# A change to a kernel

A Trainium2 kernel in Tile. Each change is traced through the code before it is run; then its result is given, and at the end why.

## The inputs

From the reference program:

~~~python
D_MODEL = 1024
BATCH = 1
SEQ = 512
DEPTH = 1
HEAD_DIM_A = 64
WIDTH_A = D_MODEL // 2
N_HEADS_A = WIDTH_A // HEAD_DIM_A
HEAD_DIM_B = 64
WIDTH_B = D_MODEL // 2
N_HEADS_B = WIDTH_B // HEAD_DIM_B
CONV_K = 5
CHUNK = 64
N_DIR = 2
N_GROUPS = 4
EXPERTS_PER_GROUP = 8
N_EXPERTS = N_GROUPS * EXPERTS_PER_GROUP
TOP_K = 2
D_EXPERT = D_MODEL // 4
N_MOD = 6
EPS = 1e-6
NEG_INF = -1e30
SPLIT_WIDTHS = (3 * WIDTH_A, WIDTH_A, 2 * N_DIR * N_HEADS_A,
                2 * WIDTH_B, WIDTH_B, WIDTH_B, 2 * N_DIR * N_HEADS_B, 2 * D_MODEL)
D_IN = sum(SPLIT_WIDTHS)
SPLIT_POINTS = tuple(sum(SPLIT_WIDTHS[: i + 1]) for i in range(len(SPLIT_WIDTHS) - 1))
kernel_name = "hybrid_gdn_mlstm_hiermoe_adaln"
~~~

The reference program's inputs, by name, type and shape:

~~~text
x: float32 [1, 512, 1024]
c: float32 [1, 1024]
ada_w: float32 [1, 1024, 6144]
ada_b: float32 [1, 6144]
norm_mix_g: float32 [1, 1024]
norm_ffn_g: float32 [1, 1024]
w_in: float32 [1, 1024, 6208]
gdn_conv_w: float32 [1, 5, 1536]
gdn_a_log: float32 [1, 2, 8]
gdn_dt_bias: float32 [1, 2, 8]
gdn_norm_g: float32 [1, 64]
mlstm_conv_w: float32 [1, 5, 1024]
mlstm_i_bias: float32 [1, 2, 8]
mlstm_f_bias: float32 [1, 2, 8]
mlstm_norm_g: float32 [1, 512]
w_branch_a: float32 [1, 512, 1024]
w_branch_b: float32 [1, 512, 1024]
w_out: float32 [1, 1024, 1024]
router_group: float32 [1, 1024, 4]
router_expert: float32 [1, 1024, 32]
w_gate: float32 [1, 32, 1024, 256]
w_up: float32 [1, 32, 1024, 256]
w_down: float32 [1, 32, 256, 1024]
final_norm_g: float32 [1024]
~~~

## The kernel

This version passes the check below. Parts that the changes do not touch are left out, as marked.

~~~python
from contextlib import ExitStack
from itertools import chain, islice
import concourse.bass as bass
import concourse.tile as tile
from concourse import mybir
F32 = mybir.dt.float32
F32R = mybir.dt.float32r
I32 = mybir.dt.int32
AF = mybir.ActivationFunctionType
OP = mybir.AluOpType
AX = mybir.AxisListType
PSUM = bass.MemoryType.PSUM
D, S, H, HD = 1024, 512, 8, 64
KD = D // 128
NT = S // 128
NCH = S // 64
NE, FE = 32, 256
# ... lines 18 to 63 left out
    same = (i // 64) == (j // 64)
# ... lines 65 to 87 left out
def bcast_rows(ap_tensor, offset, n, parts=128):
    return bass.AP(tensor=ap_tensor, offset=offset, ap=[[0, parts], [1, n]])
def hybrid_kernel(tc, ins, out, consts_in):
    nc = tc.nc
    ctx = ExitStack()
    with ctx:
        _body(tc, nc, ctx, ins, out, consts_in)
def _body(tc, nc, ctx, ins, out, consts_in):
    V, A, G, PE, DMA = nc.vector, nc.scalar, nc.gpsimd, nc.tensor, nc.sync
    x, w_in, ada_w = ins["x"][0], ins["w_in"][0], ins["ada_w"][0]
    pc = ctx.enter_context(tc.tile_pool(name="consts", bufs=1, side="left"))
# ... lines 99 to 105 left out
    def ps(tag, shape=None):
        uid[0] += 1
        n, b = psum["tags"][tag]
        return psum["pool"].tile([128, n], F32, name=f"ps_{tag}{uid[0]}", tag=tag, bufs=b)
# ... lines 110 to 114 left out
    def move(key, dst, src, scale=None, default="a", choices="av"):
# ... lines 116 to 130 left out
    ident = pc.tile([128, 128], F32, name="ident")
    DMA.dma_start(ident, consts_in[:, 0:128])
    cst = sm.tile([128, len(KEPT) - 1, 128], F32, name="cst")
    C = {k: cst[:, i, :] for i, k in enumerate(KEPT[1:])}
# ... lines 135 to 142 left out
    half = pc.tile([128, 16], F32, name="half")
    V.memset(half, -0.5)
    def rsqrt_small(dst, src, n):
        return G.tensor_tensor(dst, src, half[:src.shape[0], :n], op=OP.pow)
# ... lines 147 to 154 left out
    V.tensor_scalar(cT, cT, 0.5, None, op0=OP.mult)
# ... lines 156 to 164 left out
    ppr = pr.enter_context(tc.tile_pool(name="proj", bufs=1, side="right"))
# ... lines 166 to 171 left out
    s1 = st1.enter_context(tc.tile_pool(name="gtmp", bufs=1, side="right"))
# ... lines 173 to 175 left out
    p0 = st0.enter_context(tc.tile_pool(name="start", bufs=1, side="left"))
# ... lines 177 to 179 left out
    RAWP = nb("wraw", 2, 3)
    def load_w(src, n, name, first=False):
        raw = ppr.tile([128, KD, 128], F32, name=name + "_raw", tag="wraw", bufs=RAWP)
# ... lines 183 to 192 left out
    EARLY = [512, 0, 640, 128]
    early = {}
    def early_w(i):
        if i == 0:
            early[i] = load_w([(w_in[:, 2048:2080], 0, 32), (w_in[:, 4128:4160], 32, 32)], 64, "wg"), 64
        else:
            c0 = EARLY[i - 1]
            early[i] = load_w([(w_in[:, c0:c0 + 128], 0, 128)], 128, f"w{c0}", i > 1), 128
    adaw = {}
    def ada_load(q):
        adaw[q] = p0.tile([128, KD, 2, 256], F32, name=f"adaw{q}", tag="adaw", bufs=3)
        for b in range(2):
            c0 = b * D + q * 256
# ... lines 206 to 217 left out
    ss = p0.tile([128, NT], F32, name="ss")
# ... lines 219 to 238 left out
    in_order = ctx.enter_context(ExitStack())
    in_order.enter_context(tc.manual_schedule(engines={mybir.EngineType.PE}))
# ... lines 241 to 268 left out
    for nm, n in (("gdn_conv_w", 12), ("mlstm_conv_w", 8)):
# ... lines 270 to 282 left out
        if c0 in EARLY:
# ... lines 284 to 300 left out
    for i, nm in enumerate(("gdn_dt_bias", "mlstm_f_bias", "mlstm_i_bias", "gdn_a_log")):
# ... lines 302 to 315 left out
    V.tensor_scalar(bet, bet, 0.5, 0.5, op0=OP.mult, op1=OP.add)
# ... lines 317 to 319 left out
    A.activation(az, az, AF.Exp, scale=-1.0)
    ea = s1.tile([128, 16], F32, name="ea")
    A.activation(ea, bias[:, 3], AF.Exp)
    A.activation(az, az, AF.Ln, bias=1.0)
    V.scalar_tensor_tensor(zf, zf, 0.0, az, op0=OP.max, op1=OP.add)
# ... lines 325 to 361 left out
    tmp = s1.tile([128, NT, 2, 16], F32, name="yrow")
# ... lines 363 to 389 left out
    def mlstm_scalars():
        st1 = ctx.enter_context(ExitStack())
        s1 = st1.enter_context(tc.tile_pool(name="mtmp", bufs=1, side="left"))
# ... lines 393 to 395 left out
        V.tensor_tensor(aa, ii, yb, op=OP.subtract)
# ... lines 397 to 461 left out
        for _ in range(n):
# ... lines 463 to 469 left out
        A.activation(th, p, AF.Tanh, scale=0.5)
# ... lines 471 to 493 left out
        A.activation(th, ac, AF.Tanh, scale=0.5)
        sh = (lambda a: a.rearrange("p (n c) -> p n c", n=NCH)) if len(dst.shape) == 3 else (lambda a: a)
        V.scalar_tensor_tensor(dst, sh(th), 1.0, sh(ac), op0=OP.add, op1=OP.mult)
# ... lines 497 to 504 left out
    def to_scan(src, d, hp, swap):
        for hh in range(2):
            r0 = (1 - hh if swap else hh) * 64
# ... lines 508 to 526 left out
    def gdn_pair(hp):
# ... lines 528 to 533 left out
        for j, col0 in ((0, 512), (1, 0)):
            p = proj_tile(col0 + hp * 128)
            nm = f"{j}_{hp}"
# ... lines 537 to 548 left out
        A.activation(nrm, nrm, AF.Exp, scale=-0.5)
# ... lines 550 to 581 left out
    def gdn_value(hp):
        p = proj_tile(1024 + hp * 128)
        nm = f"v{hp}"
# ... lines 585 to 598 left out
        for _ in g_:
# ... lines 600 to 646 left out
    mdr = dram("mdr", [4, D])
# ... lines 648 to 655 left out
    def mod_chunk(q):
        i, c0 = q // 4, (q % 4) * 256
# ... lines 658 to 663 left out
        for h in range(2):
# ... lines 665 to 667 left out
            for k in range(4):
                kk = h * 4 + k
# ... lines 670 to 697 left out
    pb = stB.enter_context(tc.tile_pool(name="mlstm", bufs=1, side="right"))
# ... lines 699 to 701 left out
    def mlstm_pair(hp):
# ... lines 703 to 713 left out
        A.activation(to, p, AF.Tanh, scale=0.5)
# ... lines 715 to 746 left out
        tot = pb.tile([128, 2, 2, NT, 65], F32, name=f"tot{hp}", tag="tot", bufs=nb("tot", 1, 2))
# ... lines 748 to 806 left out
        hv = hb.rearrange("p t h c -> p h t c")
# ... lines 808 to 825 left out
        V.scalar_tensor_tensor(to, to, 1.0, p, op0=OP.add, op1=OP.mult)
# ... lines 827 to 903 left out
    def scan():
        px_ = stC.enter_context(tc.tile_pool(name="scan", bufs=1, side="left"))
        z = None
        for s in range(NCH):
# ... lines 908 to 915 left out
            for hh in range(2):
                s_ = halves[hh]
                for d in range(2):
                    both(f"zv{s}{hh}{d}", z[s_, hh, d], vp[s_, :, ch[d]],
                         bes[s_, s, d].unsqueeze(2).to_broadcast([64, 4, 64]), OP.mult, "g")
# ... lines 921 to 927 left out
            if s < NCH - 1:
                vs = px_.tile([128, 2, 4, 64], F32, name=f"vs{s}", tag="vs", bufs=nb("vs", 1, 2))
                V.tensor_tensor(vs, pv, eks[:, s].unsqueeze(3).to_broadcast([128, 2, 4, 64]), op=OP.mult)
# ... lines 931 to 933 left out
            if s < NCH - 1:
                p = ps("c")
                pu = p.rearrange("p (d a j) -> p d a j", d=2, a=4)
                for d in range(2):
                    for hp in range(4):
                        for hh in range(2):
                            PE.matmul(pu[halves[1 - hh], d, hp], kst[halves[hh], hp, ch[d]], vs[halves[hh], d, hp],
                                      start=True, stop=True)
                nz = px_.tile([128, 2, 2, 4, 64], F32, name=f"z{s + 1}", tag="z", bufs=2)
                for hh in range(2):
                    s_ = halves[1 - hh]
                    if s:
                        both(f"nz{s}{hh}", nz[s_, hh], z[s_, hh], egw[s_, s].unsqueeze(3).to_broadcast([64, 2, 4, 64]),
                             OP.mult, "g")
                        V.tensor_tensor(nz[s_, hh], nz[s_, hh], pu[s_], op=OP.add)
                    else:
                        move(f"nz{s}{hh}", nz[s_, hh], pu[s_])
# ... lines 951 to 968 left out
    for i in range(2):
        DMA.dma_start(grw[0:4, i * 64:i * 64 + 64], bass.AP(tensor=ins["gdn_norm_g"].tensor,
                      offset=ins["gdn_norm_g"].offset, ap=[[0, 4], [1, 64]]))
    DMA.dma_start(grw[4:8], ins["mlstm_norm_g"].rearrange("a (k p) -> (a k) p", p=128))
    p = ps("m")
    PE.transpose(p[:, :8], grw, C["ident"][:8, :8])
    V.tensor_scalar(gcol, p[:, :8], 0.5, None, op0=OP.mult)
    def branch_operand(i, src):
        move(f"bh{i}", brT[i // 4][0][:, i % 4], src, gcol[:, i:i + 1])
        V.scalar_tensor_tensor(brT[i // 4][1][:, i % 4], src, gcol[:, i:i + 1], brT[i // 4][0][:, i % 4].bitcast(F32),
                               op0=OP.mult, op1=OP.subtract)
    def branch_out(w, i0, j2, fin):
        raw = ppr.tile([128, 4, 256], F32, name=f"br{i0}_{j2}_raw", tag="wraw", bufs=RAWP)
        hi = ppr.tile([128, 4, 256], F32R, name=f"br{i0}_{j2}_hi", tag="whi", bufs=nb("whi", 2, 3))
        lo = ppr.tile([128, 4, 256], F32R, name=f"br{i0}_{j2}_lo", tag="wlo", bufs=nb("wlo", 2, 3))
        DMA.dma_start(raw, w[:, j2 * 256:j2 * 256 + 256].rearrange("(k p) n -> p k n", p=128))
        move(f"bwh{i0}{j2}", hi, raw, choices="avg")
        both(f"bwl{i0}{j2}", lo, raw, hi.bitcast(F32), OP.subtract, "g")
        x0, x1 = brT[i0 // 4]
        for jj in range(2):
            c = slice(jj * 128, jj * 128 + 128)
# ... lines 990 to 994 left out
            fin(j2 * 2 + jj, p)
# ... lines 996 to 999 left out
    def first_branch():
        for hp in range(4):
# ... lines 1002 to 1004 left out
            if eng(f"s2{hp}", "a", "avg") == "a":
                A.activation(s2, o, AF.Square)
# ... lines 1007 to 1009 left out
            V.tensor_reduce(r, s2, axis=AX.X, op=OP.add)
            V.tensor_scalar(r, r, 1.0 / 64, EPS, op0=OP.mult, op1=OP.add)
            rsqrt_small(r, r, NCH)
            both(f"on{hp}", o, o, r.unsqueeze(2).to_broadcast([128, NCH, 64]), OP.mult)
# ... lines 1014 to 1033 left out
    def second_branch():
        def merge(j, p):
# ... lines 1036 to 1039 left out
            both(f"yl{j}", yT[1][:, j], mg, yT[0][:, j].bitcast(F32), OP.subtract)
# ... lines 1041 to 1046 left out
    for c, n in (("p", 5), ("s", 8), ("g", 20), ("m", 28), ("d", 16)):
        for _ in range(n - ORDER_B.count(c) - ORDER_C.count(c) - (ORDER_A.count(c) if c == "g" else 0)):
            take(todo[c], 1)
    stC.close()
    stG.close()
    pE = ctx.enter_context(tc.tile_pool(name="post", bufs=1, side="left"))
    hh = [pE.tile([128, 2, D], F32, name=f"h1{j}", tag="h1", bufs=2) for j in range(2)]
    h1 = [hh[t // 2][:, t % 2] for t in range(NT)]
    low = ctx.enter_context(tc.tile_pool(name="low", bufs=1, side="left"))
    LOW = {"la": 2}
    LOWQ = ("la", "la", "lb", "lc")
    stY = ctx.enter_context(ExitStack())
    pya = stY.enter_context(tc.tile_pool(name="yacc", bufs=1, side="left"))
    yacc = [h1[j // 2][:, j % 2 * S:j % 2 * S + S] for j in range(KD)]
    stBr = ctx.enter_context(ExitStack())
# ... lines 1062 to 1066 left out
    for c in "mgfd":
        while take(todo[c], 1):
            pass
    stBr.close()
    mod_rows()
    stB.close()
    stM.close()
    pY = stY.enter_context(tc.tile_pool(name="ytile", bufs=1, side="left"))
    yT = [pY.tile([128, KD, S], F32R, name=f"yT{i}") for i in range(2)]
    modb = pY.tile([128, D], F32, name="modb")
    DMA.dma_start(modb, bass.AP(tensor=mdr.tensor, offset=mdr.offset + 2 * D, ap=[[0, 128], [1, D]]))
    pO = stY.enter_context(tc.tile_pool(name="outw", bufs=1, side="left"))
    def load_out():
        raws = []
        for q in range(4):
            raw = low.tile([128, 2, 512], F32, name=f"wor{q}", tag=LOWQ[q], bufs=LOW.get(LOWQ[q], 1))
            DMA.dma_start(raw, ins["w_out"][0][q * 256:q * 256 + 256, 0:512]
                          .rearrange("(k p) n -> p k n", p=128))
            raws.append(raw)
        return raws
    def out_weights(raws):
        w = []
        for q, raw in enumerate(raws):
            hi = pO.tile([128, 2, 512], F32R, name=f"woh{q}", tag="woh", bufs=4)
            lo = pO.tile([128, 2, 512], F32R, name=f"wol{q}", tag="wol", bufs=4)
            move(f"woh{q}", hi, raw, choices="avg")
            both(f"wol{q}", lo, raw, hi.bitcast(F32), OP.subtract, "g")
            w.append((hi, lo))
        return w
    for _ in chain(operands(), second_branch()):
        pass
    wo = [out_weights(load_out())]
    for t in range(NT):
        DMA.dma_start(h1[t], x[t * 128:t * 128 + 128])
# ... lines 1101 to 1107 stand in the diff
    stW = ctx.enter_context(ExitStack())
    pw = stW.enter_context(tc.tile_pool(name="expw", bufs=1, side="right"))
    RAW = 9
    EXTRA = 4
    def weight_tile(nm):
        return pw.tile([128, 2048], F32, name="wr" + nm, tag="wraw", bufs=RAW)
    def load_part(r, e, c):
        if c == 2:
            DMA.dma_start(r.rearrange("p (e k n) -> p e k n", e=1, k=2), ins["w_down"][0, e].rearrange("e (k p) n -> p e k n", p=128))
        else:
            for b, nm in enumerate(("w_gate", "w_up")):
                DMA.dma_start(r[:, b * 1024:b * 1024 + 1024], ins[nm][0, e]
                              .rearrange("e (p k) n -> p (e k n)", p=128)[:, c * 1024:c * 1024 + 1024])
    WTS = {}
    h1d = dram("h1d", [S, D])
    order = []
    for e in range(NE + 1):
        order += ([(e, 0), (e, 1)] if e < NE else []) + [(e - 1, 2)] * (e > 0)
    PLACES = RAW + EXTRA + 3
    which = {}
    def slot(nm, i):
        j = i % PLACES
        if j < RAW:
            return weight_tile(nm)
        pool, tag, n = ((pwx, "wx", EXTRA) if j < RAW + EXTRA else (pE, "h1", 2) if j < PLACES - 1 else (pw3, "w3", 1))
        return pool.tile([128, 2048], F32, name="wr" + nm, tag=tag, bufs=n)
    def load_ahead(limit):
        while len(WTS) < min(limit, len(order)):
            i = len(WTS)
            e, c = order[i]
            WTS[e, c] = slot(f"{e}_{c}", i)
            if e >= FIXED and e not in which:
                which[e] = nc.values_load(eid[0:1, e:e + 1], engines=[mybir.EngineType.SP], min_val=0, max_val=NE - 1,
                                          skip_runtime_bounds_check_because="a permutation of the experts")
            load_part(WTS[e, c], slice(e, e + 1) if e < FIXED else bass.ds(which[e], 1), c)
    def kept(shape, name, dt=F32):
        return pk.tile(shape, dt, name=name)
    iot = kept([128, 256], "iot")
    G.iota(iot, pattern=[[1, 256]], base=0, channel_multiplier=0, allow_small_or_imprecise_dtypes=True)
    slots = kept([128, 8], "slots")
    zero = kept([128, 32], "zero")
    V.memset(zero, 0.0)
    acol = kept([128, 2, KD], "acol")
    DMA.dma_start(acol, mdr[0:2].rearrange("i (p k) -> p i k", p=128))
    ss = kept([128, NT], "ss2")
    e12 = kept([128, NT, 2, 4, 8], "e12")
    cnt = kept([128, NT, 32], "cnt")
    base = kept([128, NT, 32], "base")
    local = kept([128, NT, 32], "local")
    eid = kept([128, 32], "eid", I32)
    colsp = kept([128, 32, 2 * NT], "colsp", I32)
    G.memset(colsp[0:1], 0)
    cols = kept([128, 32, 2 * NT], "cols", I32)
# ... lines 1161 to 1166 left out
    cslot, oslot = (kept([128, 32], nm) for nm in ("cslot", "oslot"))
    stR = ctx.enter_context(ExitStack())
    prt = stR.enter_context(tc.tile_pool(name="route", bufs=1, side="right"))
    stT = ctx.enter_context(ExitStack())
    prl = stT.enter_context(tc.tile_pool(name="logits", bufs=1, side="right"))
    rw = prl.tile([128, KD, 36], F32, name="rw")
# ... lines 1173 to 1175 left out
    DMA.dma_start(mrows, mdr[0:2].rearrange("i (k p) -> (i k) p", p=128))
    more_consts(prt, ROUTE)()
    V.tensor_copy(slots, C["slots"][:, 0:8])
    wraw = []
    for q in range(2):
        r = weight_tile(f"o{q}").rearrange("p (k n) -> p k n", k=4)
# ... lines 1182 to 1185 left out
    PE.transpose(p[:, :16], mrows, C["ident"][:16, :16])
    mcol = prl.tile([128, 2, KD], F32, name="mcol")
    V.tensor_copy(mcol.rearrange("p i k -> p (i k)"), p[:, :16])
    rws = prl.tile([128, KD, 36], F32, name="rws")
    V.tensor_tensor(rws, rw, mcol[:, 1].unsqueeze(2).to_broadcast([128, KD, 36]), op=OP.mult)
    rwt = prl.tile([128, 36], F32, name="rwt")
    V.tensor_reduce(rwt, rws.rearrange("p k n -> p n k"), axis=AX.X, op=OP.add)
    V.tensor_tensor(rw, rw, mcol[:, 0].unsqueeze(2).to_broadcast([128, KD, 36]), op=OP.mult)
# ... lines 1194 to 1201 left out
    V.tensor_scalar(rev, iot[:, 0:32], -1.0, 64.0, op0=OP.mult, op1=OP.add)
    V.tensor_scalar(modb, modb, 0.5, None, op0=OP.mult)
    pcnt = ps("m")
    trir, onesr = (prt.tile([128, 128], F32R, name=nm) for nm in ("trir", "onesr"))
    A.activation(trir, C["tri128s1"], AF.Copy)
    A.activation(onesr, C["ones"], AF.Copy)
    gmx = prt.tile([128, NT], F32, name="gmx")
    def logits_in(t, c):
        hT = prl.tile([128, 4, 128], F32, name=f"hT{t}{c}", tag="hT", bufs=2)
        p = ps("c")
        for k in range(4):
            PE.transpose(p[:, k * 128:(k + 1) * 128], h1[t][:, (c * 4 + k) * 128:(c * 4 + k + 1) * 128], C["ident"])
        move(f"lh{t}{c}", hT.rearrange("p k c -> p (k c)"), p)
        sq = prl.tile([128, 512], F32, name=f"sq{t}{c}", tag="sq", bufs=1)
        A.activation(sq, h1[t][:, c * 512:c * 512 + 512], AF.Square, accum_out=s2[:, c, t:t + 1])
# ... lines 1217 to 1220 left out
    def norm_scale(t):
        sc = ss[:, t:t + 1]
        V.tensor_scalar(sc, s2[:, 1, t:t + 1], s2[:, 0, t:t + 1], 1.0 / D, op0=OP.add, op1=OP.mult)
        rsqrt_small(sc, sc, 1)
    def split_x(t, pool, tags, bufs):
        xv = h1[t].rearrange("q (p k) -> q k p", k=KD)
        hi, lo = (pool.tile([128, 1024], F32R, name=f"x{i}_{t}", tag=tags[i], bufs=bufs[i])
                  .rearrange("q (k p) -> q k p", k=KD) for i in range(2))
        if t < 2:
            full = prl.tile([128, 1024], F32, name=f"xf{t}").rearrange("q (k p) -> q k p", k=KD) if t == 0 else xf[0]
            xf.append(full)
            A.activation(full, xv, AF.Copy, scale=ss[:, t:t + 1])
            A.activation(hi, full, AF.Copy)
            G.tensor_tensor(lo, full, hi.bitcast(F32), op=OP.subtract)
        else:
            A.activation(hi, xv, AF.Copy, scale=ss[:, t:t + 1])
            yield
            V.scalar_tensor_tensor(lo, xv, ss[:, t:t + 1], hi.bitcast(F32), op0=OP.mult, op1=OP.subtract)
        xs[t] = hi, lo
        yield
    def choose(t):
        def small(shape, name, dt=F32):
            return prt.tile(shape, dt, name=f"{name}_{t}", tag=name, bufs=2)
        sc = ss[:, t:t + 1]
        V.scalar_tensor_tensor(lg[:, t], lg[:, t], sc, rc, op0=OP.mult, op1=OP.add)
        yield
        V.scalar_tensor_tensor(lg[:, t], pl[:, 144 + t * 36:180 + t * 36], sc, lg[:, t], op0=OP.mult, op1=OP.add)
        yield
        gl, el = lg[:, t, 0:4], lg[:, t, 4:36]
        gq, gi, q, at = small([128, 4], "gq"), small([128, 1], "gi"), small([128, 32], "q"), small([128, 1], "at")
        V.tensor_reduce(gmx[:, t:t + 1], gl, axis=AX.X, op=OP.max)
        yield
        V.scalar_tensor_tensor(gq, gl, gmx[:, t:t + 1], rev[:, 0:4], op0=OP.is_ge, op1=OP.mult)
        yield
        V.tensor_reduce(gi, gq, axis=AX.X, op=OP.max)
# ... lines 1256 to 1258 left out
        V.tensor_tensor(el.rearrange("p (g e) -> p g e", g=4), el.rearrange("p (g e) -> p g e", g=4),
                        gq.unsqueeze(2).to_broadcast([128, 4, 8]), op=OP.add)
        yield
        o = e12[:, t].rearrange("p i g e -> p i (g e)")
        for i in range(2):
            V.tensor_reduce(m12[:, t, i:i + 1], el, axis=AX.X, op=OP.max)
            yield
            V.scalar_tensor_tensor(q, el, m12[:, t, i:i + 1], rev, op0=OP.is_ge, op1=OP.mult)
            yield
            V.tensor_reduce(at, q, axis=AX.X, op=OP.max)
            yield
            V.tensor_scalar(o[:, i], rev, at, None, op0=OP.is_equal)
# ... lines 1271 to 1277 left out
        V.tensor_tensor_scan(es[t][:, 1], es[t][:, 0].bitcast(F32), zero, 0.0, op0=OP.add, op1=OP.add)
        yield
    def run(*gens):
        for g in gens:
            for _ in g:
                pass
    def weave(main, others, n=1):
        i = 0
        for _ in main:
# ... lines 1287 to 1289 left out
        for _ in others:
            pass
    def rank(t, es):
# ... lines 1293 to 1302 left out
        V.tensor_reduce(rowf, row, axis=AX.X, op=OP.add)
# ... lines 1304 to 1318 left out
        for _ in range(lead):
# ... lines 1320 to 1327 left out
    in_order = ctx.enter_context(ExitStack())
    in_order.enter_context(tc.manual_schedule(engines={mybir.EngineType.PE, mybir.EngineType.Activation,
                                                       mybir.EngineType.DVE, mybir.EngineType.Pool}))
    hT, es, ohs, xs, parts, xf = {}, {}, {}, {}, {}, []
    def out_split(q):
        raw = wraw[q]
# ... lines 1334 to 1377 left out
    xall = pm.tile([128, KD, 2 * S + SEG], F32, name="xall")
# ... lines 1379 to 1386 left out
    def dispatch(t, engines, ready=(), part=range(4)):
        for k2, engine in zip(part, engines):
            p = ready[k2] if k2 in ready else bank(t, k2)
            for k in range(2):
                kk = 2 * k2 + k
                po, xo = p[:, k * 256:k * 256 + 256], xall[:, kk, t * 256:t * 256 + 256]
                if engine == "v":
                    V.tensor_scalar(xo, po, acol[:, 0, kk:kk + 1], acol[:, 1, kk:kk + 1], op0=OP.mult, op1=OP.add)
                else:
                    A.activation(xo, po, AF.Identity, scale=acol[:, 0, kk:kk + 1], bias=acol[:, 1, kk:kk + 1])
                yield
    pwx = stX.enter_context(tc.tile_pool(name="expw2", bufs=1, side="left"))
    load_ahead(RAW + EXTRA)
    ready = {}
    pwd = None
    def route_dispatch():
        for t in range(NT):
            yield from dispatch(t, [eng(f"di{t}{k2}", dflt, "av") for k2, dflt in enumerate(("aaav", "aava", "vava", "vava")[t])],
                                ready if t == 0 else ())
    def route_input(t):
        yield from split_x(t, *((low, ("la", "lb"), (2, 1)) if t == NT - 1 else (pwd, ("dh", "dl"), (1, 1))))
# ... lines 1408 to 1411 left out
    def route_columns():
        for t in range(2, NT):
            yield from columns(t)
    def route_ranks():
        for t in range(2, NT):
            rank(t, es[t])
            yield
    def route_counts():
        pv = pcnt[:, 0:384].rearrange("p (t e) -> p t e", t=NT)
        V.tensor_copy(cnt, pv[:, :, 32:64])
        yield
        V.scalar_tensor_tensor(base, cnt, -1.0, pv[:, :, 64:96], op0=OP.mult, op1=OP.add)
        yield
        V.scalar_tensor_tensor(cols.rearrange("p e t -> p t e")[:, 0:NT], iot[:, 0:NT].unsqueeze(2).to_broadcast([128, NT, 32]), 256.0,
                               base, op0=OP.mult, op1=OP.add)
        yield
        for t in range(NT):
            V.tensor_tensor(off[:, t + 1], off[:, t], cnt[:, t], op=OP.add)
            yield
        V.tensor_scalar(cols.rearrange("p e t -> p t e")[:, NT:], off[:, 0:NT], float(CAP), None, op0=OP.min)
# ... lines 1432 to 1434 left out
    def route_groups():
        V.tensor_tensor(ge, lg[:, :, 0:4], gmx.unsqueeze(2).to_broadcast([128, NT, 4]), op=OP.subtract)
        yield
    def route_zero():
        G.memset(xall[:, :, 2 * S:], 0.0)
# ... lines 1440 to 1443 left out
    def route_logits_in():
        nonlocal pwd
        hT[1, NT - 1] = logits_in(NT - 1, 1)
        stT.close()
        pwd = stX.enter_context(tc.tile_pool(name="expd", bufs=1, side="left"))
# ... lines 1449 to 1452 left out
    steps = {"B": route_banks(), "L": route_logits_in(), "O": route_logits_out(), "s": route_scale(),
             "c": last2, "k": cx[0], "D": route_dispatch(), "X": route_input(NT - 2), "Y": route_input(NT - 1), "r": route_ranks(), "C": choose(NT - 1),
             "K": route_columns(), "T": route_counts(), "G": route_groups(), "Z": route_zero()}
    for ch in ROUTE_ORDER:
        next(steps[ch], None)
    run(*steps.values())
    stR.close()
    stP.close()
    psum["pool"] = ctx.enter_context(tc.tile_pool(name="psum2", bufs=1, space=PSUM))
# ... lines 1462 to 1464 left out
    px = stX.enter_context(tc.tile_pool(name="expx", bufs=1, side="left"))
    gt2 = px.tile([128, 768], F32, name="gt2")
    for i, (n, w) in enumerate(((64, 512), (64, 512), (32, 256), (32, 256), (32, 256), (32, 256))):
        r, c, o = ((i, 0, i * 512) if i < 2 else (i - 2, 512, (i - 2) * 256))
        DMA.dma_start(gt2[r * n:r * n + n, c:c + w], bass.AP(tensor=mdr.tensor, offset=mdr.offset + 3 * D + o, ap=[[0, n], [1, w]]))
    ybuf = dram("ybuf", [2 * S, D])
    skip = "the tables are built on the chip from counts that add up to 2*S"
    XW = CAP + SEG
    xin = [pool.tile([128, KD, XW], F32, name=f"xin{i}", tag=tag, bufs=1)
           for i, (pool, tag) in enumerate(((low, "lc"), (pwd, "dh"), (pwd, "dl"), (low, "lb")))]
    for x_ in xin:
        G.memset(x_, 0.0)
    def expert_in(cols, xg):
        vs = nc.values_load_multi_w_load_instructions(
            cols, engines=[mybir.EngineType.Activation], min_val=0, max_val=2 * S,
            skip_runtime_bounds_check_because=skip)[1]
        for t in range(NT):
            o = slice(t * SEG, t * SEG + SEG)
            if len(vs) > NT:
                o = bass.ds(nc.s_assert_within(vs[NT + t], 0, CAP, skip_runtime_bounds_check_because="the table is bounded by CAP")
                            if t else 0, SEG)
            A.activation(xg[:, :, o], xall[:, :, bass.ds(vs[t], SEG)], AF.Copy)
    def up(p, xg, w, wide):
        for n in (64, 32)[:1 + wide]:
            for kk in range(KD):
                r = w[kk // 4].rearrange("p (b k n) -> p b k n", b=2, k=4)[:, :, kk % 4]
                f = dict(start=(kk == 0), stop=(kk == KD - 1))
                if n == 64:
                    for b in range(2):
                        PE.matmul(p[64 * b:64 * b + 64, 0:256], xg[:, kk, 0:64], r[:, b], **f)
                else:
                    for g in range(4):
                        PE.matmul(p[32 * g:32 * g + 32, 256:384], xg[:, kk, 64:96], r[:, g // 2, g % 2 * 128:g % 2 * 128 + 128], **f)
    def activate(p, nm, wide):
        n = 384 if wide else 256
        act = px.tile([64, 384], F32, name="act" + nm, tag="act", bufs=1)[:, 0:n]
        A.activation(act, p[0:64, 0:n], AF.Tanh, scale=0.5)
# ... lines 1502 to 1504 left out
    def turn(act, nm, wide):
        p = ps("m")
        n = CAP if wide else NARROW
        pv = p[:, 0:2 * n].rearrange("p (j c) -> p j c", j=2)
        i64 = C["ident"][0:64, 0:64]
# ... lines 1510 to 1513 left out
        at = px.tile([128, 2, CAP], F32, name="at" + nm, tag="at", bufs=2)[:, :, 0:n]
        A.activation(at, pv, AF.Copy)
        return at
    def down(at, w, wide):
        p = ps("d")
        for j in range(2):
            for c in range(2):
                PE.matmul(p[64 * c:64 * c + 64, 0:512], at[:, j, 0:64], w[:, j * D + c * 512:j * D + c * 512 + 512],
                          start=(j == 0), stop=(j == 1))
        for j in range(2 if wide else 0):
            for c in range(4):
                PE.matmul(p[32 * c:32 * c + 32, 512:768], at[:, j, 64:96], w[:, j * D + c * 256:j * D + c * 256 + 256],
                          start=(j == 0), stop=(j == 1))
        return p
    def gated(p, nm, wide):
        n = 768 if wide else 512
        y = low.tile([128, D], F32, name="y" + nm, tag="la", bufs=2)[:, 0:n]
        V.tensor_tensor(y, p[:, 0:n], gt2[:, 0:n], op=OP.mult)
        return y
    def write(y, ix, parts=1):
        return G.indirect_dma_start(out=ybuf.rearrange("r (a n) -> (r a) n", a=parts), out_offset=bass.IndirectOffsetOnAxis(ap=ix, axis=0),
                                    in_=y, in_offset=None, bounds_check=parts * 2 * S - 1, oob_is_err=False).ins
    def t32(nm, n=32):
        return px.tile([128, n], F32, name=nm)
    jcol, pcol = slots[:, 4:5], slots[:, 5:6]
    tot = off[:, NT]
    big = px.tile([128, NT, 32], F32, name="big")
    first = t32("first")
    idx, idxp = (px.tile([128, 2, 32], I32, name=nm) for nm in ("idx", "idxp"))
    bend, bstart = t32("bend"), t32("bstart")
    nvi = px.tile([128, 1], I32, name="nvi")
    tmp, most, num2 = t32("tmp"), t32("most"), t32("num2", 2)
    def rows_of(idx, tot, first, s=slice(0, NE)):
        for i, (n, s0) in enumerate(((64, 0), (32, 64))):
            parts = 128 // n
            V.tensor_scalar(num2[:, 0:1], pcol, float(n), None, op0=OP.is_ge)
            for j in range(2, parts):
                V.scalar_tensor_tensor(num2[:, 0:1], pcol, float(n * j), num2[:, 0:1], op0=OP.is_ge, op1=OP.add)
            V.scalar_tensor_tensor(num2[:, 1:2], num2[:, 0:1], -float(n), pcol, op0=OP.mult, op1=OP.add)
            V.tensor_scalar(num2[:, 1:2], num2[:, 1:2], float(s0), None, op0=OP.add)
            V.tensor_scalar(tmp[:, s], tot[:, s], num2[:, 1:2], 16384.0, op0=OP.is_le, op1=OP.mult)
            V.tensor_tensor(tmp[:, s], tmp[:, s], first[:, s], op=OP.add)
            V.tensor_scalar(tmp[:, s], tmp[:, s], num2[:, 1:2], float(parts), op0=OP.add, op1=OP.mult)
# ... lines 1557 to 1563 stand in the diff
        V.scalar_tensor_tensor(over, tot, float(NARROW), over, op0=OP.is_gt, op1=OP.max)
        V.tensor_tensor_scan(bstart, over, zero, 0.0, op0=OP.add, op1=OP.add)
        V.scalar_tensor_tensor(tmp, iot[:, 0:32], bstart[:, 31:32], bstart, op0=OP.add, op1=OP.subtract)
        V.scalar_tensor_tensor(rank, bstart, -1.0, tmp, op0=OP.add, op1=OP.subtract)
        V.tensor_tensor(rank, rank, over, op=OP.mult)
        V.tensor_tensor(rank, rank, tmp, op=OP.add)
        V.tensor_tensor(perm, rank.unsqueeze(1).to_broadcast([128, NE - FIXED, 32]),
# ... lines 1571 to 1576 stand in the diff
        V.tensor_reduce(dst[rows, FIXED:], prod[rows], axis=AX.X, op=OP.add)
# ... lines 1578 to 1590 stand in the diff
    rowi = kept([128, NT, 2], "rowi", I32)
    def late_tables():
        for dst, src in ((cslot, cnt), (oslot, off[:, 0:NT])):
            V.tensor_tensor(big, src, slots[:, 0:NT].unsqueeze(2).to_broadcast([128, NT, 32]), op=OP.mult)
            yield
            V.tensor_reduce(dst, big.rearrange("p t e -> p e t"), axis=AX.X, op=OP.add)
            yield
        V.tensor_tensor(big, local, base, op=OP.subtract)
        yield
        V.tensor_tensor(big, big, off[:, 0:NT], op=OP.add)
        yield
        V.tensor_tensor(big, big, first.unsqueeze(1).to_broadcast([128, NT, 32]), op=OP.add)
        yield
        e2 = e12.rearrange("p t i g e -> p t i (g e)")
        for i in range(2):
            V.tensor_tensor(e2[:, :, i], e2[:, :, i], big, op=OP.mult)
            yield
        rowf = tmp[:, 0:NT * 2]
        V.tensor_reduce(rowf, e2.rearrange("p t i e -> p (t i) e"), axis=AX.X, op=OP.add)
        yield
        V.tensor_copy(rowi.rearrange("p t i -> p (t i)"), rowf)
        yield
        A.activation(ge, ge, AF.Exp)
        yield
        V.tensor_reduce(pgr, ge, axis=AX.X, op=OP.add)
        yield
        V.tensor_tensor(e21, m12[:, :, 1], m12[:, :, 0], op=OP.subtract)
        yield
        A.activation(e21, e21, AF.Exp)
        yield
        V.reciprocal(pgr, pgr)
        yield
        V.tensor_scalar(wv[:, 0], e21, 1.0, None, op0=OP.add)
        yield
        V.reciprocal(wv[:, 0], wv[:, 0])
        yield
        V.scalar_tensor_tensor(wv[:, 0], wv[:, 0], 0.5, pgr, op0=OP.mult, op1=OP.mult)
# ... lines 1628 to 1651 stand in the diff
        V.tensor_tensor(bstart, bend, bstart, op=OP.subtract)
        yield
        V.tensor_copy(nvi, bend[:, 31:32])
        yield
    at, py, wrote = {}, {}, []
# ... lines 1657 to 1666 stand in the diff
        y = gated(py.pop(l), f"{l}", wide)
        for i, c in enumerate((slice(0, 512), slice(512, 768))[:1 + wide]):
# ... lines 1669 to 1678 stand in the diff
            pu = ps("m")
            up(pu, xin[e % 4], [WTS[e, c] for c in range(2)], e < WIDE)
            done += 2
            load_ahead(PLACES + done)
            act = activate(pu, f"{e}", e < WIDE)
            if e + 2 < NE:
                expert_in((cols if e + 2 < FIXED else colsp)[0:1, e + 2], xin[(e + 2) % 4])
            for _ in range(3):
                next(late, None)
        if b >= 0:
            py[b] = down(at[b], WTS[b, 2], b < WIDE)
            done += 1
            load_ahead(PLACES + done)
            if b >= NE - 2:
                finish(b)
        if e < NE:
# ... lines 1695 to 1701 stand in the diff
    rr = [pw.tile([128, 2048], F32, name=f"rr{t}", tag="wraw", bufs=RAW).rearrange("p (i d) -> p i d", i=2) for t in range(NT)]
# ... lines 1703 to 1771 stand in the diff
                                 in_offset=bass.IndirectOffsetOnAxis(ap=rowi[:, t, i:i + 1], axis=0))
    s4 = t32("s4", 2)
    hv = [hb[t // 2][:, t % 2] for t in range(NT)]
    ctx.enter_context(tc.manual_schedule(engines={mybir.EngineType.Activation, mybir.EngineType.DVE,
# ... lines 1776 to 1810 stand in the diff
    A.activation(r0[:, cs[1]], r1[:, cs[1]], AF.Copy, scale=sc)
    store(last, r1[:, cs[0]], cs[0])
    store(last, r0[:, cs[1]], cs[1])
_INS = ["x", "c", "ada_w", "ada_b", "norm_mix_g", "norm_ffn_g", "w_in", "gdn_conv_w", "gdn_a_log",
        "gdn_dt_bias", "gdn_norm_g", "mlstm_conv_w", "mlstm_i_bias", "mlstm_f_bias", "mlstm_norm_g",
        "w_branch_a", "w_branch_b", "w_out", "router_group", "router_expert", "w_gate", "w_up", "w_down",
        "final_norm_g"]
_OUTS = [((1, 512, 1024), "float32")]
def kernel(**inputs):
    import numpy as _np
    import concourse.bacc as _bacc
    import concourse.tile as _tile
    from concourse import mybir as _mybir
    from concourse.bass_utils import run_bass_kernel_spmd as _run
    nc = _bacc.Bacc("TRN2", target_bir_lowering=False, num_devices=1)
    arrays, args = {}, {}
    for name in _INS + ["consts"]:
        a = make_consts() if name == "consts" else _np.ascontiguousarray(inputs[name])
        arrays[f"in_{name}_dram"] = a
        args[name] = nc.dram_tensor(f"in_{name}_dram", a.shape, _mybir.dt.from_np(a.dtype), kind="ExternalInput").ap()
    shape, dtype = _OUTS[0]
    out = nc.dram_tensor("out_0_dram", shape, _mybir.dt.from_np(_np.dtype(dtype)), kind="ExternalOutput").ap()
# ... lines 1833 to 1837 left out
~~~

## The check

Each version is built for the chip and then run in the instruction-level simulator with its race detector on. The run must end, and the outputs must be finite and agree with the reference within bounds. A version can fail by a data race, a semaphore race, a deadlock, NaN or inf, wrong values, a read of memory that it has not written, or a refusal by the build. The simulator fills memory that was never written with NaN and refuses most reads of bytes that still belong to an earlier tile. Tile gives a tile its slot at its first write; tiles of one tag take their slots in the order in which the code first writes them, while other ready work may be reordered; a deadlock over slots is found when the kernel is built. The race detector takes semaphore waits and drains, with what follows from them, as order. Queue order serves between TensorE's matmuls and transposes, except in the row-tile case below; on another engine it does not order a compute instruction's write after an earlier compute instruction's read, whatever the distance. It also counts as data races, when nothing orders them, two engines on one PSUM bank and 32-partition quadrant, reads included; two matmuls from different row tiles of one tiling mode into one bank and quadrant; and two Pool instructions in which different Q7 cores both read or both write the same 16 partitions, the cores being counted from each operand's start partition. A wait on an engine's compute instruction covers its earlier compute instructions. Most reads of SBUF or PSUM bytes last written under another tensor's name are refused, padding included.

## Change 1, to the kernel above

~~~diff
--- before.py
+++ after.py
@@ -1101,7 +1101,7 @@
     pr.close()
     stS.close()
     CAP, NARROW = 96, 64
-    FIXED, WIDE = 8, 12
+    FIXED, WIDE = 6, 8
     SEG = 32
     NV = 2 * (2 * S // SEG)
     pk = ctx.enter_context(tc.tile_pool(name="routed", bufs=1, side="right"))
@@ -1557,7 +1557,7 @@
             V.tensor_scalar(idx[:, i, s], tmp[:, s], num2[:, 0:1], None, op0=OP.add)
             yield
     rank, over, perm, prod = t32("rank"), t32("over"), t32("perm", 32 * (NE - FIXED)), t32("prod", 32 * (NE - FIXED))
-    totp, firstp = t32("totp"), t32("firstp")
+    totp, firstp, totm = t32("totp"), t32("firstp"), t32("totm")
     perm, prod = (x_.rearrange("p (s e) -> p s e", e=32) for x_ in (perm, prod))
     def order_of_steps():
         V.tensor_scalar(over, iot[:, 0:32], float(FIXED), None, op0=OP.is_lt)
@@ -1571,6 +1571,20 @@
                         iot[:, FIXED:32].unsqueeze(2).to_broadcast([128, NE - FIXED, 32]), op=OP.is_equal)
         yield from permuted(tmp, iot[:, 0:32], slice(0, 1))
         V.tensor_copy(eid[0:1, FIXED:], tmp[0:1, FIXED:])
+        V.tensor_tensor_scan(first, tot, zero, 0.0, op0=OP.add, op1=OP.add)
+        V.tensor_tensor(first, first, tot, op=OP.subtract)
+    def held():
+        V.tensor_reduce(most, cnt.rearrange("p t e -> p e t"), axis=AX.X, op=OP.max)
+        yield
+        V.tensor_scalar(over, rank, float(WIDE), None, op0=OP.is_ge)
+        V.scalar_tensor_tensor(over, tot, float(NARROW), over, op0=OP.is_gt, op1=OP.mult)
+        yield
+        V.scalar_tensor_tensor(over, tot, float(CAP), over, op0=OP.is_gt, op1=OP.max)
+        V.scalar_tensor_tensor(over, most, float(SEG), over, op0=OP.is_gt, op1=OP.max)
+        yield
+        V.tensor_tensor(totm, tot, over, op=OP.mult)
+        V.tensor_tensor(totm, tot, totm, op=OP.subtract)
+        yield
     def permuted(dst, table, rows=slice(0, 128)):
         V.tensor_tensor(prod[rows], perm[rows], table[rows].unsqueeze(1).to_broadcast([rows.stop, NE - FIXED, 32]), op=OP.mult)
         yield
@@ -1578,13 +1592,15 @@
         yield
     def tables():
         one = slice(0, 1)
+        yield from held()
+        yield from rows_of(idx, totm, first)
         for t in range(NT):
             yield from permuted(tmp, base[:, t], one)
             V.tensor_scalar(colsp[one, FIXED:, t], tmp[one, FIXED:], 256.0 * t, None, op0=OP.add)
             if t:
                 yield from permuted(tmp, off[:, t], one)
                 V.tensor_scalar(colsp[one, FIXED:, NT + t], tmp[one, FIXED:], float(CAP), None, op0=OP.min)
-        yield from permuted(totp, tot)
+        yield from permuted(totp, totm)
         yield from permuted(firstp, first)
         yield from rows_of(idxp, totp, firstp, slice(FIXED, NE))
         yield from late_tables()
@@ -1628,24 +1644,12 @@
         yield
         V.tensor_tensor(wv[:, 1], wv[:, 0], e21, op=OP.mult)
         yield
-        V.tensor_reduce(most, cnt.rearrange("p t e -> p e t"), axis=AX.X, op=OP.max)
-        yield
-        V.tensor_scalar(bstart, most, float(SEG), None, op0=OP.is_gt)
-        yield
-        V.scalar_tensor_tensor(bstart, tot, float(CAP), bstart, op0=OP.is_gt, op1=OP.max)
-        yield
-        V.tensor_scalar(rank, rank, float(WIDE), None, op0=OP.is_ge)
-        yield
-        V.scalar_tensor_tensor(rank, tot, float(NARROW), rank, op0=OP.is_gt, op1=OP.mult)
-        yield
-        V.tensor_tensor(bstart, bstart, rank, op=OP.max)
-        yield
         V.tensor_scalar(bend, most, float(SEG), 1.0, op0=OP.is_gt, op1=OP.add)
         yield
         for b in range(2, 128 // SEG):
             V.scalar_tensor_tensor(bend, most, float(SEG * b), bend, op0=OP.is_gt, op1=OP.add)
             yield
-        V.tensor_tensor(bstart, bstart, bend, op=OP.mult)
+        V.tensor_tensor(bstart, over, bend, op=OP.mult)
         yield
         V.tensor_tensor_scan(bend, bstart, zero, 0.0, op0=OP.add, op1=OP.add)
         yield
@@ -1657,10 +1661,6 @@
     for i in range(2):
         expert_in(cols[0:1, i], xin[i])
     for _ in order_of_steps():
-        pass
-    V.tensor_tensor_scan(first, tot, zero, 0.0, op0=OP.add, op1=OP.add)
-    V.tensor_tensor(first, first, tot, op=OP.subtract)
-    for _ in rows_of(idx, tot, first):
         pass
     def finish(l):
         wide = l < WIDE
@@ -1669,10 +1669,81 @@
             wrote.append(write(y[:, c], (idx if l < FIXED else idxp)[:, i, l:l + 1], 2 + 2 * i))
             if len(wrote) > 1:
                 tc.declare_no_dep(wrote[-1], wrote[-2], reason="the experts' rows are disjoint, and so are an expert's slots")
+    def overflow():
+        nblk = nc.values_load(nvi[0:1, 0:1], min_val=0, max_val=NV, skip_runtime_bounds_check_because=skip)
+        with tc.For_i(0, nblk, 1) as i:
+            num = t32("num", 1)
+            V.tensor_copy(num, iot[:, bass.ds(i, 1)])
+            one = most
+            V.tensor_scalar(one, bend, num, None, op0=OP.is_le)
+            ef = t32("ef", 1)
+            V.tensor_reduce(ef, one, axis=AX.X, op=OP.add)
+            ei = px.tile([128, 1], I32, name="ei")
+            V.tensor_scalar(ei, ef, float(NE - 1), None, op0=OP.min)
+            V.tensor_scalar(one, iot[:, 0:32], ef, None, op0=OP.is_equal)
+            def of_expert(nm, table):
+                v = t32(nm, 1)
+                V.tensor_tensor(tmp, one, table, op=OP.mult)
+                V.tensor_reduce(v, tmp, axis=AX.X, op=OP.add)
+                return v
+            b0 = of_expert("b0", bstart)
+            V.tensor_tensor(b0, num, b0, op=OP.subtract)
+            V.tensor_scalar(b0, b0, float(SEG), None, op0=OP.mult)
+            jj = t32("jj", 1)
+            V.tensor_tensor(jj, jcol, b0, op=OP.add)
+            V.tensor_tensor(big, base, one.unsqueeze(1).to_broadcast([128, NT, 32]), op=OP.mult)
+            c0 = t32("c0", NT)
+            V.tensor_reduce(c0, big, axis=AX.X, op=OP.add)
+            V.scalar_tensor_tensor(c0, iot[:, 0:NT], 256.0, c0, op0=OP.mult, op1=OP.add)
+            ci = px.tile([128, NT], I32, name="ci")
+            V.tensor_scalar(ci, c0, b0, 2.0 * S, op0=OP.add, op1=OP.min)
+            ix = px.tile([128, 1], I32, name="ixv")
+            far = of_expert("far", cslot)
+            V.tensor_scalar(far, far, jj, 4096.0, op0=OP.is_le, op1=OP.mult)
+            for nm, table in (("r0", oslot), ("r1", first)):
+                V.tensor_tensor(far, far, of_expert(nm, table), op=OP.add)
+            V.tensor_tensor(ix, far, jj, op=OP.add)
+            ev = nc.values_load(ei[0:1, 0:1], engines=[mybir.EngineType.SP], min_val=0, max_val=NE - 1,
+                                skip_runtime_bounds_check_because=skip)
+            raw = [weight_tile(f"v_{c}") for c in range(3)]
+            for c in range(3):
+                load_part(raw[c], bass.ds(ev, 1), c)
+            gtv = pwx.tile([128, 2048], F32, name="gtv", tag="wx", bufs=EXTRA)[:, 0:D]
+            DMA.dma_start(gtv, bass.AP(tensor=mdr.tensor, offset=mdr.offset + 3 * D, ap=[[0, 128], [1, D]]))
+            x_in = xin[0]
+            expert_in(ci[0:1], x_in)
+            pu = ps("m")
+            for kk in range(KD):
+                r = raw[kk // 4].rearrange("p (b k n) -> p b k n", b=2, k=4)[:, :, kk % 4]
+                PE.matmul(pu.rearrange("q (b n) -> q b n", b=2), x_in[:, kk], r, start=(kk == 0), stop=(kk == KD - 1))
+            act = xin[1].rearrange("p k n -> p (k n)")[:, 0:FE]
+            A.activation(act, pu[:, 0:FE], AF.Tanh, scale=0.5)
+            V.scalar_tensor_tensor(act, act, 1.0, pu[:, 0:FE], op0=OP.add, op1=OP.mult)
+            V.tensor_tensor(act, act, pu[:, FE:2 * FE], op=OP.mult)
+            p = ps("m")
+            for j in range(2):
+                PE.matmul(p[:, j * 128:j * 128 + 128], act[:, j * 128:j * 128 + 128], C["ident"], start=True, stop=True)
+            atv = xin[1].rearrange("p k n -> p (k n)")[:, 512:768]
+            A.activation(atv, p[:, 0:256], AF.Copy)
+            p = ps("d")
+            for j in range(2):
+                for c in range(2):
+                    PE.matmul(p[:, c * 512:(c + 1) * 512], atv[:, j * 128:j * 128 + 128],
+                              raw[2][:, j * D + c * 512:j * D + (c + 1) * 512], start=(j == 0), stop=(j == 1))
+            y = low.tile([128, D], F32, name="yv", tag="la", bufs=2)
+            V.tensor_tensor(y, p, gtv, op=OP.mult)
+            write(y, ix)
     late = tables()
     done = 0
     for e in range(NE + 1):
         b, l = e - 1, e - 2
+        if e == NE - 2:
+            run(late)
+            in_order.close()
+            overflow()
+            in_order = ctx.enter_context(ExitStack())
+            in_order.enter_context(tc.manual_schedule(engines={mybir.EngineType.PE, mybir.EngineType.Activation,
+                                                               mybir.EngineType.DVE, mybir.EngineType.Pool}))
         if 0 <= l < NE - 2:
             finish(l)
         if e < NE:
@@ -1695,7 +1766,6 @@
             at[e] = turn(act, f"{e}", e < WIDE)
             for _ in range(0 if e > 8 else 2):
                 next(late, None)
-    run(late)
     in_order.close()
     fg = pw.tile([128, 2048], F32, name="fg", tag="wraw", bufs=RAW)[:, 0:D]
     DMA.dma_start(fg, bass.AP(tensor=ins["final_norm_g"].tensor, offset=ins["final_norm_g"].offset, ap=[[0, 128], [1, D]]))
@@ -1703,69 +1773,6 @@
     hb = [pw.tile([128, 2048], F32, name=f"hb{j}", tag="wraw", bufs=RAW).rearrange("p (t d) -> p t d", t=2) for j in range(2)]
     for j in range(2):
         DMA.dma_start(hb[j], h1d[j * 256:j * 256 + 256].rearrange("(t p) d -> p t d", p=128))
-    nblk = nc.values_load(nvi[0:1, 0:1], min_val=0, max_val=NV, skip_runtime_bounds_check_because=skip)
-    with tc.For_i(0, nblk, 1) as i:
-        num = t32("num", 1)
-        V.tensor_copy(num, iot[:, bass.ds(i, 1)])
-        one = most
-        V.tensor_scalar(one, bend, num, None, op0=OP.is_le)
-        ef = t32("ef", 1)
-        V.tensor_reduce(ef, one, axis=AX.X, op=OP.add)
-        ei = px.tile([128, 1], I32, name="ei")
-        V.tensor_scalar(ei, ef, float(NE - 1), None, op0=OP.min)
-        V.tensor_scalar(one, iot[:, 0:32], ef, None, op0=OP.is_equal)
-        def of_expert(nm, table):
-            v = t32(nm, 1)
-            V.tensor_tensor(tmp, one, table, op=OP.mult)
-            V.tensor_reduce(v, tmp, axis=AX.X, op=OP.add)
-            return v
-        b0 = of_expert("b0", bstart)
-        V.tensor_tensor(b0, num, b0, op=OP.subtract)
-        V.tensor_scalar(b0, b0, float(SEG), None, op0=OP.mult)
-        jj = t32("jj", 1)
-        V.tensor_tensor(jj, jcol, b0, op=OP.add)
-        V.tensor_tensor(big, base, one.unsqueeze(1).to_broadcast([128, NT, 32]), op=OP.mult)
-        c0 = t32("c0", NT)
-        V.tensor_reduce(c0, big, axis=AX.X, op=OP.add)
-        V.scalar_tensor_tensor(c0, iot[:, 0:NT], 256.0, c0, op0=OP.mult, op1=OP.add)
-        ci = px.tile([128, NT], I32, name="ci")
-        V.tensor_scalar(ci, c0, b0, 2.0 * S, op0=OP.add, op1=OP.min)
-        ix = px.tile([128, 1], I32, name="ixv")
-        far = of_expert("far", cslot)
-        V.tensor_scalar(far, far, jj, 4096.0, op0=OP.is_le, op1=OP.mult)
-        for nm, table in (("r0", oslot), ("r1", first)):
-            V.tensor_tensor(far, far, of_expert(nm, table), op=OP.add)
-        V.tensor_tensor(ix, far, jj, op=OP.add)
-        ev = nc.values_load(ei[0:1, 0:1], engines=[mybir.EngineType.SP], min_val=0, max_val=NE - 1,
-                            skip_runtime_bounds_check_because=skip)
-        raw = [weight_tile(f"v_{c}") for c in range(3)]
-        for c in range(3):
-            load_part(raw[c], bass.ds(ev, 1), c)
-        gtv = pwx.tile([128, 2048], F32, name="gtv", tag="wx", bufs=EXTRA)[:, 0:D]
-        DMA.dma_start(gtv, bass.AP(tensor=mdr.tensor, offset=mdr.offset + 3 * D, ap=[[0, 128], [1, D]]))
-        x_in = low.tile([128, KD, NT * SEG], F32, name="xgv", tag="lc", bufs=1)
-        expert_in(ci[0:1], x_in)
-        pu = ps("m")
-        for kk in range(KD):
-            r = raw[kk // 4].rearrange("p (b k n) -> p b k n", b=2, k=4)[:, :, kk % 4]
-            PE.matmul(pu.rearrange("q (b n) -> q b n", b=2), x_in[:, kk], r, start=(kk == 0), stop=(kk == KD - 1))
-        act = low.tile([128, KD, NT * SEG], F32, name="actv", tag="lb", bufs=1).rearrange("p k n -> p (k n)")[:, 0:FE]
-        A.activation(act, pu[:, 0:FE], AF.Tanh, scale=0.5)
-        V.scalar_tensor_tensor(act, act, 1.0, pu[:, 0:FE], op0=OP.add, op1=OP.mult)
-        V.tensor_tensor(act, act, pu[:, FE:2 * FE], op=OP.mult)
-        p = ps("m")
-        for j in range(2):
-            PE.matmul(p[:, j * 128:j * 128 + 128], act[:, j * 128:j * 128 + 128], C["ident"], start=True, stop=True)
-        atv = pwd.tile([128, KD, XW], F32, name="atv", tag="dh", bufs=1).rearrange("p k n -> p (k n)")[:, 0:256]
-        A.activation(atv, p[:, 0:256], AF.Copy)
-        p = ps("d")
-        for j in range(2):
-            for c in range(2):
-                PE.matmul(p[:, c * 512:(c + 1) * 512], atv[:, j * 128:j * 128 + 128],
-                          raw[2][:, j * D + c * 512:j * D + (c + 1) * 512], start=(j == 0), stop=(j == 1))
-        y = low.tile([128, D], F32, name="yv", tag="la", bufs=2)
-        V.tensor_tensor(y, p, gtv, op=OP.mult)
-        write(y, ix)
     for t in range(NT):
         for i in range(2):
             G.indirect_dma_start(out=rr[t][:, i], out_offset=None, in_=ybuf,
@@ -1776,35 +1783,37 @@
                                                   mybir.EngineType.Pool}))
     def add(t, i, c=slice(0, D)):
         V.scalar_tensor_tensor(hv[t][:, c], rr[t][:, i, c], wv[:, i, t:t + 1], hv[t][:, c], op0=OP.mult, op1=OP.add)
+    def rsqrt(sc):
+        V.tensor_tensor(sc, sc, half[:, 0:1], op=OP.pow)
     def scale(t):
         sc = ss[:, t:t + 1]
         V.tensor_scalar(sc, sc, 1.0 / D, EPS, op0=OP.mult, op1=OP.add)
-        rsqrt_small(sc, sc, 1)
+        rsqrt(sc)
     def store(t, ap, c=slice(0, D)):
         DMA.dma_start(out[0, t * 128:(t + 1) * 128, c], ap)
+    def final(t):
+        V.scalar_tensor_tensor(rr[t][:, 1], hv[t], ss[:, t:t + 1], fg, op0=OP.mult, op1=OP.mult)
+        store(t, rr[t][:, 1])
     last = NT - 1
     for t in range(last):
         add(t, 0)
+        add(t, 1)
+        A.activation(rr[t][:, 0], hv[t], AF.Square, accum_out=ss[:, t:t + 1])
         if t:
             scale(t - 1)
-            A.activation(rr[t - 1][:, 0], hv[t - 1], AF.Copy, scale=ss[:, t - 1:t])
-            G.tensor_tensor(rr[t - 1][:, 1], rr[t - 1][:, 0], fg, op=OP.mult)
-            store(t - 1, rr[t - 1][:, 1])
-        add(t, 1)
-        A.activation(rr[t][:, 0], hv[t], AF.Square, accum_out=ss[:, t:t + 1])
+            final(t - 1)
     add(last, 0)
-    scale(last - 1)
     cs = [slice(i * 512, i * 512 + 512) for i in range(2)]
     r0, r1 = rr[last][:, 0], rr[last][:, 1]
     for i, c in enumerate(cs):
         add(last, 1, c)
         A.activation(r0[:, c], hv[last][:, c], AF.Square, accum_out=s4[:, i:i + 1])
-    V.scalar_tensor_tensor(rr[last - 1][:, 1], hv[last - 1], ss[:, last - 1:last], fg, op0=OP.mult, op1=OP.mult)
-    store(last - 1, rr[last - 1][:, 1])
+    scale(last - 1)
+    final(last - 1)
     sc = ss[:, last:NT]
     V.tensor_scalar(s4[:, 0:1], s4[:, 0:1], D * EPS, None, op0=OP.add)
     V.tensor_scalar(sc, s4[:, 1:2], s4[:, 0:1], 1.0 / D, op0=OP.add, op1=OP.mult)
-    rsqrt_small(sc, sc, 1)
+    rsqrt(sc)
     for c in cs:
         V.tensor_tensor(r1[:, c], hv[last][:, c], fg[:, c], op=OP.mult)
     V.tensor_scalar(r1[:, cs[0]], r1[:, cs[0]], sc, None, op0=OP.mult)
~~~

### Trace

1. The hunks in order.
   - `FIXED, WIDE` go from 8, 12 to 6, 8; the widths of perm, prod, eid and colsp slices follow.
   - `totm` is added, 32 floats per partition.
   - The `first` scan moves into `order_of_steps`; `held()` is new and writes most, over, totm.
   - `tables()` now starts with `held()` and `rows_of(idx, totm, first)`; `totp` comes from totm.
   - `late_tables` loses the most/bstart/rank lines and takes `over` instead.
   - The `rows_of(idx, tot, first)` drained before the expert loop is removed.
   - `overflow()` holds the `For_i` block, with xin[0] and xin[1] as operands in place of low "lc", low "lb" and pwd "dh". It keeps tags "wraw", "wx", "la" and psum "m", "d".
   - At `e == NE - 2` the code runs `run(late)`, closes `in_order`, calls `overflow()` and reopens `in_order`.
   - The old `run(late)` and the old loop after the experts are removed.
   - The tail puts the pow on Vector, reorders adds and squares, and adds `final`.

2. Who writes the tables that `held()` reads? `cnt` comes from `route_counts`, `rank` from `order_of_steps`, drained before `late` is advanced, and `tot` is `off[:, NT]`. `over` is rewritten after its last use in the rank computation. `most` is written whole on the first step. Later `late_tables` reads `over` and `most`; the printed lines between do not rewrite either. `first` is written in `order_of_steps` before `rows_of` adds it. `totm` is written whole, then overwritten by `tot - totm`. These closings hold.

3. Is `idx` ready for `finish(0)`, which runs at e = 2? `held()` has 4 yields and `rows_of` has one per i, so 2. Six reach the second idx write. Closed.

4. Is `colsp` ready for expert 6, the first non-fixed one? It is read at e = 4 by `expert_in((cols if e + 2 < FIXED else colsp)...)`, placed before that expert's advances, so after e = 0..3: 20 advances.
   - Yields: held 4, rows_of 2, total 6.
   - t = 0: `permuted` yields 2, total 8. Its colsp write comes on advance 9.
   - t = 1, 2, 3: two `permuted` each, 4 yields, totals 12, 16, 20.
   - `V.tensor_scalar(colsp[one, FIXED:, NT + t], ...)` for t = 3 follows yield 20, so it runs on advance 21.
   
   The register load for expert 6 therefore precedes that write in code order. The cell still holds the 0 of `G.memset(colsp[0:1], 0)`. The fourth segment of xg would land at column 0 rather than at `min(off, CAP)`, over tokens already placed there. In the earlier version FIXED = 8 gave 30 advances against a need of 15. This is a finite wrong-value fault for expert 6, if the kernel runs at all.

5. Which operands of `overflow()` are live across it? It stands before `finish(28)`, `up(30)` and `down(29)`.
   - xin: `expert_in` for 30 wrote xin[2] at e = 28, and for 31 wrote xin[3] at e = 29. xin[0] last served `up(28)` and xin[1] `up(29)`, both earlier. x_in has XW = 128 columns, so `x_in[:, kk]` is 128 x 128. `act` takes columns 0:256 and `atv` 512:768 of 1024. No overlap.
   - psum "d": py[28] is held, since `finish(28)` comes after the loop. The bufs of "d" are in left-out lines 1462 to 1464, so that is left undecided.
   - "la": y of finish(27) is already written out by its own scatters, and those precede the loop.

6. Do the weight tags have room inside the loop? `order` gives two entries for e = 0, then three per e, so expert e's first entry has index 3e - 1. For e = 30: 89 = (30,0), 90 = (30,1), 91 = (29,2). For e = 31: 92 = (31,0), 93 = (31,1), 94 = (30,2). Then 95 = (31,2). There are 96 entries.
   `load_ahead(PLACES + done)` with PLACES = 9 + 4 + 3 = 16: `done` at the start of e = 30 is 60 + 29 = 89, and already at 80 the limit reaches 96. So all 96 tiles have had their load DMAs written before `overflow()`.
   Places, i % 16: 80..88 go to 0..8, "wraw". 89, 90, 91, 92 go to 9, 10, 11, 12, "wx". 93 and 94 go to "h1", 95 to "w3".

7. "wraw": tiles 80..88 have been consumed. 88 = (28,2), read by `down(28)` at e = 29; 86 and 87 = (29,0), (29,1), read by `up(29)`. The three `weight_tile(f"v_{c}")` can take slots 0, 1, 2. Closed.

8. "wx": the loop has `gtv = pwx.tile([128, 2048], F32, name="gtv", tag="wx", bufs=EXTRA)`, with EXTRA = 4, first written by the DMA right after. All four slots belong to 89, 90, 91, 92. Their readers:
   - 89 and 90: `up(pu, xin[e % 4], [WTS[e, c] ...])` at e = 30;
   - 91: `down(at[b], WTS[b, 2], ...)` at b = 29, e = 30;
   - 92: `up` at e = 31.
   
   All four stand after `overflow()` in the code. Could those matmuls be moved ahead? So gtv needs a release that can only come after the loop, and the readers come after the loop. The cycle does not depend on timing or trip count. In the earlier version the loop stood after `down(31)`, where all four tiles were dead.

9. Remaining tail: `rsqrt` on Vector takes two SBUF operands of shape [128, 1], both starting at partition 0, so the same quadrant; `ss` and `half` are written. `scale(t - 1)` follows the accumulate Square of t - 1. `final` overwrites rr[t][:, 1] after `add(t, 1)` read it. Vector and ScalarE dependencies here are within named tiles that Tile tracks. No fault found.

10. Weighing: two faults stand. Step 4 gives wrong values for expert 6, which needs the kernel to run. Step 8 is a slot wait with no possible release, certain on every schedule and met while the kernel is scheduled at build time. The undecided bufs of "d" would only add to it. The forecast is a deadlock over the four "wx" slots at gtv.

Verdict before the run: it deadlocks (chance of passing: 3 in 100).

### Result

The version deadlocked.

~~~text
DeadlockException: Deadlock detected!
Tile gtv_8487 (needed by I-8429, BassTileLoopBlock from kernel.py::1674) is waiting for a slot of tag 'wx' of pool 'expw2' (bufs=4); all of that tag's slots are held by wr29_2_8143, wr30_0_8107, wr30_1_8140, wr31_0_8175.
If the tiles on a line above must be live at the same time, raise bufs= for their tag or give some of them another tag.
  line 1843, in kernel: with _tile.TileContext(nc) as tc:
~~~

## Trying a fix

Step 8 found this: `gtv` is the loop block's refused tile, and `wr29_2`, `wr30_0`, `wr30_1`, `wr31_0` are its tiles 91, 89, 90, 92. `gtv` needs dead slots: "wraw", per step 7. Step 4's missing advance and step 5's live `py[28]` are mended too.

~~~diff
--- before.py
+++ after.py
@@ -1576,5 +1576,4 @@
     def held():
         V.tensor_reduce(most, cnt.rearrange("p t e -> p e t"), axis=AX.X, op=OP.max)
-        yield
         V.tensor_scalar(over, rank, float(WIDE), None, op0=OP.is_ge)
         V.scalar_tensor_tensor(over, tot, float(NARROW), over, op0=OP.is_gt, op1=OP.mult)
@@ -1709,5 +1708,5 @@
             for c in range(3):
                 load_part(raw[c], bass.ds(ev, 1), c)
-            gtv = pwx.tile([128, 2048], F32, name="gtv", tag="wx", bufs=EXTRA)[:, 0:D]
+            gtv = weight_tile("gtv")[:, 0:D]
             DMA.dma_start(gtv, bass.AP(tensor=mdr.tensor, offset=mdr.offset + 3 * D, ap=[[0, 128], [1, D]]))
             x_in = xin[0]
@@ -1738,4 +1737,6 @@
     for e in range(NE + 1):
         b, l = e - 1, e - 2
+        if 0 <= l < NE - 2:
+            finish(l)
         if e == NE - 2:
             run(late)
@@ -1745,6 +1746,4 @@
             in_order.enter_context(tc.manual_schedule(engines={mybir.EngineType.PE, mybir.EngineType.Activation,
                                                                mybir.EngineType.DVE, mybir.EngineType.Pool}))
-        if 0 <= l < NE - 2:
-            finish(l)
         if e < NE:
             pu = ps("m")
~~~

The loop takes four of nine "wraw" slots, whose tiles 80 to 88 were last read before e = 30, so `gtv` gets a slot. Dropping one yield of `held()` puts the last `colsp` write on advance 20, just before expert 6 is read. `finish(28)` now precedes the loop and frees its "d" tile. The chief remaining risk is a fault around the moved loop that the build's stop hid, such as its scatter's order against later ones; a pass is likelier. Chance of passing: 77 in 100.

The patched version was refused by the build.

~~~text
DOES NOT COMPILE: (TensorTensor: I-8662)Source Kernel "kernel:"File "kernel.py",line 1786 [INTERNAL_ERROR] [NCC_IBIR766] Instruction I-8662 (TensorTensor) cannot run on engine DVE: TensorTensor 'pow' is only supported on the Pool engine; it has no datapath on engine [DVE] and produces an out-of-bounds NEFF. This is an instruction-specific engine requirement. Please check if the opcode is allowed to run on this engine with this exact instruction configuration.
[cut]
~~~

### A second try, on top of the first

The first fault is gone: the deadlock over "wx" no longer shows, and the back end now refuses another fault of the change, which the deadlock hid. The message names I-8662, line 1786, a TensorTensor 'pow' on DVE, and says that only the Pool engine supports it; the rest of its stack is cut. The line is `V.tensor_tensor(sc, sc, half[:, 0:1], op=OP.pow)` in the new helper `rsqrt`, called by `scale` for t = 0, 1, 2 and once for the last row block. Step 9 checked that line's operands, but not whether Vector has the operation. The version before the change used `rsqrt_small`, a `G.tensor_tensor` with the same `half`. No other printed line gives Vector a power.

~~~diff
--- before.py
+++ after.py
@@ -1784,5 +1784,5 @@
         V.scalar_tensor_tensor(hv[t][:, c], rr[t][:, i, c], wv[:, i, t:t + 1], hv[t][:, c], op0=OP.mult, op1=OP.add)
     def rsqrt(sc):
-        V.tensor_tensor(sc, sc, half[:, 0:1], op=OP.pow)
+        rsqrt_small(sc, sc, 1)
     def scale(t):
         sc = ss[:, t:t + 1]
~~~

`rsqrt_small` is the form the passing version ran on the same [128, 1] columns. Pool's order stays sound: the gathers come first, then each power after Vector's `scale` line, and Vector's `final` waits for it through the named tile, so no cycle arises. No space is added. The run has not yet reached the simulator, so the moved loop, its scatter and the `colsp` count are still untested; that is the main risk. Chance of passing: 82 in 100.

The patched version passed the check.

The restored Pool power is the only line that differs between the refused version and the one that passed. The three edits of the first try were run only together, so no run shows that the dropped yield or the earlier `finish(28)` was needed. The patched version was not run on a chip. The patch cures the deadlock and the refusal. Moving `finish(28)` ahead guards against a `bufs` of "d" that stands in left-out lines, so "mended" claims too much there. It gives up the power on Vector. More advances per expert could replace the dropped yield. The second try's account of Pool's order fits only the three calls from `scale`: the last row block's power follows the line that writes `sc` from `s4`, and the Vector and ScalarE lines that read `sc` wait for it.

## Why change 1 failed

Tiles of one tag share its `bufs` slots, and a slot comes free only after the last access to the tile that holds it, here its last reader. The loop takes its slots as one block. The readers of the four tiles write to tiles of "m" and "d" that come after the loop's own in the code, and tiles of one tag are first written in that order, so no reader can go ahead of the loop. The first message names the loop block and the four tiles. Before the change the loop stood after the expert loop, when every weight tile had been read.

The second fault is one of engine choice: by the build's message, a TensorTensor 'pow' has a datapath on Pool and none on DVE. `rsqrt_small`, which issues it through `G`, protected the tail before the change.

On a chip. The build stops while the instructions are being ordered, so no program exists and nothing reaches a chip.

The trace in hindsight. Step 8 decided the deadlock, on the count of step 6. Step 9 fell short: it checked the operands of `rsqrt` but not whether Vector has the operation, and its "No fault found" is wrong. Step 10's count of two faults is therefore one short.

Step 5 left "d" open, and the runs do not settle it, because the patched version puts `finish(28)` before the loop. Step 4's late `colsp` write holds on a recount, but no run reached the simulator with it in place, so its wrong values were never seen; the patched version lacks it.

To carry over. When a block that takes slots of a shared tag is moved ahead of code that still reads prefetched tiles, list which tiles hold each slot at the new place and where their last readers stand. When work advanced in steps gets new steps in front, or its results are read earlier, recount the advances made before each read. When an operation is moved to another engine, check that the engine has it before checking its operands.
